# A change to a kernel

A Trainium2 kernel in Tile. Each change is traced through the code before it is run; then its result is given, and at the end why.

## The inputs

From the reference program:

~~~python
D_MODEL = 1024
BATCH = 1
SEQ = 512
DEPTH = 2
CHUNK = 64
Q_BLOCK = 128
N_A_LAYERS = DEPTH // 2
N_B_LAYERS = DEPTH - N_A_LAYERS
A_HEADS = 8
A_HEAD_DIM = D_MODEL // (2 * A_HEADS)
B_HEADS = 16
B_HEAD_DIM = D_MODEL // B_HEADS
LEFT_CHUNKS = 8
BAND_CHUNKS = LEFT_CHUNKS + 1
MAX_REL_DIST = 256
D_FF = -(-8 * D_MODEL // (3 * 256)) * 256
ROPE_THETA = 10000.0
LN_EPS = 1e-5
SUBLN_EPS = 1e-5
DEEPNORM_ALPHA = (2 * DEPTH) ** 0.25
DEEPNORM_BETA = (8 * DEPTH) ** -0.25
DEPTH_2 = 1
D_MIX = D_MODEL
D_A = D_MIX // 2
D_B = D_MIX - D_A
A_HEADS_2 = 4
A_BLOCK = 128
A_HEAD_DIM_2 = D_A // A_HEADS_2
B_HEADS_2 = 4
B_DK = D_B // 2
B_DV = D_B
B_HEAD_K = B_DK // B_HEADS_2
B_HEAD_V = B_DV // B_HEADS_2
B_GATE_RANK = 16
B_GATE_TAU = 16.0
D_FF_2 = 4 * D_MODEL
D_IN = 2 * D_A + 2 * B_DK + 2 * B_DV + B_GATE_RANK
EPS = 1e-6
_drawn_inputs = setup_inputs
def setup_inputs(seed=0):
    out = dict(first_inputs(seed))
    for name, value in second_inputs(seed + 1).items():
        if name != "x":
            out[name + "_2"] = value
    return out
def setup_inputs(seed=0):
    import zlib
    import numpy as np
    out = dict(_drawn_inputs(seed))
    spreads = {}
    factors = {'a_subln_g': 6.804,
     'b_rel_bias': 5.287,
     'gmlp_ln_g_2': 10.06,
     'gmlp_ln_b_2': 24.146,
     'gla_out_g_2': 2.927,
     'gmlp_bs_2': 3.905,
     'gmlp_out_g_2': 3.164}
    for name, (base, spread) in spreads.items():
        noise = np.random.default_rng([zlib.crc32(name.encode()), seed]).standard_normal(out[name].shape)
        drawn = base * np.exp(spread * noise) if base else spread * noise
        out[name] = __import__('jax').numpy.asarray(drawn.astype(out[name].dtype))
    for name, factor in factors.items():
        out[name] = (out[name] * factor).astype(out[name].dtype)
    return out
~~~

## The kernel

This version passes the check below.

~~~python
import math
from contextlib import ExitStack
import numpy as np
import concourse.bass as bass
import concourse.tile as tile
from concourse import mybir
from concourse._compat import with_exitstack
F32 = mybir.dt.float32
F32R = mybir.dt.float32r
AF = mybir.ActivationFunctionType
OP = mybir.AluOpType
AX = mybir.AxisListType
PE, SP = mybir.EngineType.PE, mybir.EngineType.SP
PSUM = bass.MemoryType.PSUM
S, D = 512, 1024
NT = S // 128
KT = D // 128
FF, FF2 = 2816, 4096
ALPHA = 4 ** 0.25
LAMBDA_INIT = 0.8 - 0.6 * math.exp(-0.3 * 0)
NEG = float(np.finfo(np.float32).min)
EPS_LN, EPS_2 = 1e-5, 1e-6
A_ORDER = (0, 8, 1, 2, 3, 9, 4, 5, 10, 6, 7, 11)
B_ORDER = A_ORDER
A_RATE, B_RATE = 3.7, 2.15
def _rope():
    inv = np.float32(10000.0) ** (-np.arange(0, 64, 2, dtype=np.float32) / np.float32(64))
    ang = inv[:, None].astype(np.float32) * np.arange(S, dtype=np.float32)[None, :]
    c, s = np.cos(ang).astype(np.float32), np.sin(ang).astype(np.float32)
    return np.concatenate([c, c, c, c]), np.concatenate([-s, s, -s, s])
class Weights:
    def __init__(self, nc, raw, pairs, specs, n_raw, n_pairs):
        self.nc, self.raw, self.pairs, self.specs = nc, raw, pairs, specs
        self.n_raw, self.n_pairs = n_raw, n_pairs
        self.loaded, self.split, self.released = 0, 0, 0
        self.r, self.p, self.extra = {}, {}, set()
    def load(self):
        i = self.loaded
        src, (a, b), n = self.specs[i]
        t = self.raw.tile([128, 1024], F32, name="wraw")
        v = t[:, :a * b].rearrange("p (a b) -> p a b", a=a)
        if n is not None:
            self.nc.gpsimd.memset(t[:, :a * b], 0.0)
            v = v[:, :, :n]
        self.nc.sync.dma_start(v, src)
        self.r[i] = t
        self.loaded += 1
    def _split(self, pool, steps=1):
        i = self.split
        while self.loaded <= i:
            self.load()
        _, (a, b), _ = self.specs[i]
        t = self.r.pop(i)
        hi = pool.tile([128, 1024], F32R, name="whi")
        lo = pool.tile([128, 1024], F32R, name="wlo")
        n = a * b // steps
        for s in range(steps):
            sl = slice(s * n, (s + 1) * n)
            self.nc.scalar.activation(hi[:, sl], t[:, sl], AF.Copy)
            self.nc.vector.tensor_tensor(lo[:, sl], t[:, sl], hi[:, sl].bitcast(F32), op=OP.subtract)
        self.p[i] = tuple(w[:, :a * b].rearrange("p (a b) -> p a b", a=a) for w in (hi, lo))
        self.split += 1
    def ahead(self, pool, n):
        for _ in range(n):
            self.extra.add(self.split)
            self._split(pool)
    def fill(self, steps=0):
        end = len(self.specs)
        if steps:
            return self._split(self.pairs, steps)
        while self.split < min(self.released + self.n_pairs + len(self.extra), end):
            self._split(self.pairs)
        while self.loaded < min(self.split + self.n_raw, end):
            self.load()
    def get(self, i):
        return self.p[i]
    def done(self, i):
        del self.p[i]
        assert i == self.released, (i, self.released)
        self.extra.discard(i)
        self.released += 1
        self.fill()
@with_exitstack
def body(ctx, tc, ins, out, stop=None, dbg=None):
    nc = tc.nc
    ts = lambda i: slice(i * 128, (i + 1) * 128)
    def bcast(src, n):
        return bass.AP(tensor=src.tensor, offset=src.offset, ap=[[0, 128], [1, n]])
    def cols(w, r0, nk, c0, n):
        ld = w.shape[-1]
        return bass.AP(tensor=w.tensor, offset=w.offset + r0 * ld + c0, ap=[[ld, 128], [128 * ld, nk], [1, n]])
    specs, at = [], {}
    def spec(key, w, r0, nk, c0, n, pad=None):
        at[key] = len(specs)
        specs.append((cols(w, r0, nk, c0, n), (nk, pad or n), n if pad else None))
    def rows(key, w, n):
        for k in range(n):
            spec((key, k), w, 128 * k, 1, 0, D)
    wqkv = ins["a_w_qkv"]
    for n in A_ORDER:
        if n < 8:
            spec(("aq", n), wqkv, 0, 8, 128 * n, 128)
            spec(("ak", n), wqkv, 0, 8, 1024 + 128 * n, 128)
        else:
            for s in range(2):
                spec(("av", n - 8, s), wqkv, 512 * s, 4, 2048 + 256 * (n - 8), 256)
    rows("awo", ins["a_w_o"], 8)
    def ffn_specs(l):
        w = ins["ffn_w_in"][l]
        for f in range(22):
            spec(("fg", l, f), w, 0, 8, 128 * f, 128)
            spec(("fu", l, f), w, 0, 8, FF + 128 * f, 128)
        rows(("fo", l), ins["ffn_w_out"][l], 22)
    ffn_specs(0)
    wkv, wq = ins["kv_w"], ins["b_w_q"]
    for n in B_ORDER:
        if n < 8:
            spec(("bq", n), wq, 0, 8, 128 * n, 128)
            spec(("bk", n), wkv, 0, 8, 128 * n, 128)
        else:
            for s in range(2):
                spec(("bv", n - 8, s), wkv, 512 * s, 4, 1024 + 256 * (n - 8), 256)
    rows("bwo", ins["b_w_o"], 8)
    ffn_specs(1)
    win = ins["w_in_2"]
    for n, c0 in (("zq", 1024), ("zk", 1280)):
        for f in range(2):
            spec((n, f), win, 0, 8, c0 + 128 * f, 128)
    spec("zlr", win, 0, 8, 2560, 16, 128)
    for n, c0 in (("zvb", 1536), ("zg", 2048), ("zv", 512), ("zu", 0)):
        for s in range(4):
            spec((n, s), win, 256 * s, 2, c0, 512)
    for k in (4, 5, 6, 7, 0, 1, 2, 3):
        spec(("wo2", k), ins["w_out_2"], 128 * k, 1, 0, D)
    for f in range(32):
        spec(("f1", f), ins["w_ff1_2"], 0, 8, 128 * f, 128)
    rows("f2", ins["w_ff2_2"], 32)
    const = ctx.enter_context(tc.tile_pool(name="const", bufs=1))
    raw = ctx.enter_context(tc.tile_pool(name="raw", bufs=3))
    pairs = ctx.enter_context(tc.tile_pool(name="pairs", bufs=5))
    small = ctx.enter_context(tc.tile_pool(name="small", bufs=4))
    psum = ctx.enter_context(tc.tile_pool(name="psum", bufs=8, space=PSUM))
    ctx.enter_context(tc.manual_schedule(engines={PE, SP}))
    x = [const.tile([128, D], F32, name=f"x{t}") for t in range(NT)]
    xh = const.tile([128, KT, S], F32R, name="xh")
    xl = const.tile([128, KT, S], F32R, name="xl")
    W = Weights(nc, raw, pairs, specs, 3, 5)
    def load_x(t):
        nc.sync.dma_start(x[t], ins["x"][0, ts(t), :])
    load_x(0)
    load_x(1)
    W.load()
    W.load()
    load_x(2)
    load_x(3)
    ident = const.tile([128, 128], F32, name="ident")
    nc.gpsimd.memset(ident, 1.0)
    nc.gpsimd.affine_select(ident, ident, pattern=[[-1, 128]], compare_op=OP.is_equal, fill=0.0, base=0,
                            channel_multiplier=1)
    ones = const.tile([128, 1], F32, name="ones")
    nc.vector.memset(ones, 1.0)
    mhalf = const.tile([128, 8], F32, name="mhalf")
    nc.vector.memset(mhalf, -0.5)
    gb = const.tile([128, 2, D], F32, name="gb")
    def rsqrt(r, v, scale, eps):
        n = v.shape[-1]
        u = small.tile([128, 8], F32, name="rs_in")
        nc.vector.tensor_scalar(u[:, :n], v, scale, eps, op0=OP.mult, op1=OP.add)
        nc.gpsimd.tensor_tensor(r, u[:, :n], mhalf[:, :n], op=OP.pow)
    def passes(ps, lhs, rhs, first, last, lsel, rsel):
        for n, (a, b) in enumerate(((0, 0), (0, 1), (1, 0))):
            nc.tensor.matmul(ps, lhs[a][lsel], rhs[b][rsel], start=first and n == 0, stop=last and n == 2)
    def bank(*shape):
        return psum.tile([128, *(shape or (512,))], F32, name="ps")
    def load_gb(g, b=None):
        nc.sync.dma_start(gb[:, 0], bcast(g, D))
        if b is not None:
            nc.sync.dma_start(gb[:, 1], bcast(b, D))
    def transposed(t, y=None):
        y = x[t] if y is None else y
        for c in range(2):
            p = bank(4, 128)
            for k in range(4):
                nc.tensor.transpose(p[:, k, :], y[:, ts(4 * c + k)], ident)
            hi, lo = (w[:, 4 * c:4 * c + 4, ts(t)] for w in (xh, xl))
            nc.scalar.activation(hi, p, AF.Copy)
            nc.vector.tensor_tensor(lo, p, hi.bitcast(F32), op=OP.subtract)
    def layer_norm(t, banks):
        st = small.tile([128, 8], F32, name="ln_st")
        for c in range(2):
            y = x[t][:, c * 512:(c + 1) * 512]
            nc.vector.scalar_tensor_tensor(y, y, ALPHA, banks[c], op0=OP.mult, op1=OP.add, accum_out=st[:, c:c + 1])
        nc.vector.tensor_scalar(st[:, 2:3], st[:, 0:1], st[:, 1:2], -1.0 / D, op0=OP.add, op1=OP.mult)
        for c in range(2):
            y = x[t][:, c * 512:(c + 1) * 512]
            nc.scalar.activation(banks[c], y, AF.Square, bias=st[:, 2:3], accum_out=st[:, 3 + c:4 + c])
        for c in range(2):
            sl = slice(c * 512, (c + 1) * 512)
            y = x[t][:, sl]
            nc.vector.scalar_tensor_tensor(y, y, st[:, 2:3], gb[:, 0, sl], op0=OP.add, op1=OP.mult)
        nc.vector.tensor_scalar(st[:, 5:6], st[:, 3:4], st[:, 4:5], 1.0 / D, op0=OP.add, op1=OP.mult)
        rsqrt(st[:, 6:7], st[:, 5:6], 1.0, EPS_LN)
        for c in range(2):
            sl = slice(c * 512, (c + 1) * 512)
            y = x[t][:, sl]
            nc.vector.scalar_tensor_tensor(y, y, st[:, 6:7], gb[:, 1, sl], op0=OP.mult, op1=OP.add)
    todo = {}
    def later(slot, f, *a):
        todo.setdefault(slot, []).append((f, a))
    def run_slots(stream=(), quota=None):
        stream, spent = list(stream), 0.0
        for slot in range(max(todo) + 1):
            units = []
            while stream and spent < quota(slot):
                cost, f = stream.pop(0)
                spent += cost
                units.append(f)
            parts = todo.get(slot, [])
            for n in range(max(len(parts), len(units))):
                if n < len(parts):
                    f, a = parts[n]
                    f(*a)
                if n < len(units):
                    units[n]()
        for _, f in stream:
            f()
        todo.clear()
    class Out:
        def __init__(self, key, order, operand):
            self.key, self.order, self.operand = key, list(order), operand
            self.banks, self.act = {}, {}
        def __call__(self, k, t):
            if t not in self.banks:
                self.banks[t] = [bank(), bank()]
            if k not in self.act:
                self.act[k] = self.operand(k)
            w = W.get(at[self.key, k])
            act = self.act[k]
            first, last = k == self.order[0], k == self.order[-1]
            for n, (a, b) in enumerate(((0, 0), (0, 1), (1, 0))):
                for c in range(2):
                    nc.tensor.matmul(self.banks[t][c], act[a][:, ts(t)], w[b][:, 0, c * 512:(c + 1) * 512],
                                     start=first and n == 0, stop=last and n == 2)
        def done(self, k):
            W.done(at[self.key, k])
    def out_phase(o, finish, after, tail, extra):
        head = o.order[:-tail]
        for n, k in enumerate(head):
            if extra and n == len(head) - W.n_pairs:
                W.ahead(*extra)
            for t in range(NT):
                o(k, t)
            o.done(k)
        for t in range(NT):
            for n, k in enumerate(o.order[-tail:]):
                o(k, t)
                if t == NT - 1:
                    o.done(k)
                if t >= 2 and n == tail // 2 - 1:
                    after(t - 2)
            finish(t, o.banks[t])
    def out_last(o, finish, after, early):
        for t in range(3):
            for n, k in enumerate(o.order[4:]):
                o(k, t)
                if t == 2 and n == 1:
                    after(0)
            finish(t, o.banks[t])
        ks = o.order if early == 3 else o.order[4:]
        for n, k in enumerate(ks):
            o(k, 3)
            o.done(k)
            if n == (2 if early == 3 else 1):
                after(1)
            if n == 6:
                after(2)
        finish(3, o.banks[3])
    def in_tiles(keys, evac, lead=0, tails=()):
        def run(key, p, a, b):
            w = W.get(at[key])
            for k in range(KT):
                passes(p[:, a:b], w, (xh, xl), k == 0, k == KT - 1, (slice(None), k), (slice(None), k, slice(a, b)))
        early = [bank() for _ in keys[:lead]]
        for n, key in enumerate(keys[:lead]):
            run(key, early[n], 0, 256)
            if n < len(tails):
                for f in tails[n]:
                    f()
        for n, key in enumerate(keys):
            p = early[n] if n < lead else bank()
            run(key, p, 256 if n < lead else 0, 512)
            W.done(at[key])
            evac(n, p)
    def part_project(key, state, part):
        if part == 0:
            state[key] = bank()
        p, w = state[key], W.get(at[key])
        for k in range(2 * part, 2 * part + 2):
            passes(p, w, (xh, xl), k == 0, k == KT - 1, (slice(None), k), (slice(None), k))
        if part == 3:
            W.done(at[key])
            return state.pop(key)
    def part_values(name, g, t, s, p):
        w = W.get(at[name, g, s])
        for k in range(4 * s, 4 * s + 4):
            passes(p, (xh, xl), w, k == 0, k == KT - 1, (slice(None), k, ts(t)), (slice(None), k % 4))
        if t == NT - 1:
            W.done(at[name, g, s])
    def projections(order, project, values):
        stream = []
        for n in order[1:]:
            if n < 8:
                stream += [(1.3, lambda n=n, w=w, c=c: project(n, w, c)) for w in range(2) for c in range(4)]
            else:
                stream += [(1.3, lambda g=n - 8, t=t, c=c: values(g, t, c)) for t in range(NT) for c in range(2)]
        return stream
    def attention_a(oT, wo):
        with ExitStack() as es:
            pool = lambda name, bufs, **kw: es.enter_context(tc.tile_pool(name=name, bufs=bufs, **kw))
            persist, work = pool("a_const", 1), pool("a_work", 2)
            cs = persist.tile([128, 2, S], F32, name="cs")
            lp = persist.tile([128, 4, 64], F32, name="lp")
            gcol = persist.tile([128, 1], F32, name="gcol")
            aT = tuple(persist.tile([128, 4, S], F32R, name=f"aT{q}") for q in "hl")
            lam = persist.tile([128, 4], F32, name="lam")
            def load_constants():
                nc.sync.dma_start(cs[:, 0], ins["rope_cos"])
                nc.sync.dma_start(cs[:, 1], ins["rope_sin"])
                nc.sync.dma_start(lp.rearrange("p a b -> p (a b)"), bcast(ins["a_lambda"], 256))
                nc.sync.dma_start(gcol, bass.AP(tensor=ins["a_subln_g"].tensor, offset=ins["a_subln_g"].offset,
                                                ap=[[1, 128], [1, 1]]))
            def constants():
                nc.vector.tensor_scalar(gcol, gcol, 1.0 - LAMBDA_INIT, None, op0=OP.mult)
                for m in range(2):
                    nc.vector.tensor_tensor(lp[:, 2 * m], lp[:, 2 * m], lp[:, 2 * m + 1], op=OP.mult)
                    nc.vector.tensor_reduce(lam[:, m:m + 1], lp[:, 2 * m], axis=AX.X, op=OP.add)
                nc.scalar.activation(lam[:, 0:2], lam[:, 0:2], AF.Exp)
                nc.vector.tensor_tensor(lam[:, 2:3], lam[:, 0:1], lam[:, 1:2], op=OP.subtract)
                nc.vector.tensor_scalar(lam[:, 3:4], lam[:, 2:3], LAMBDA_INIT, None, op0=OP.add)
                for a in aT:
                    nc.vector.memset(a[:, 3, 256:384].bitcast(F32), 0.0)
            qk, V, state = {}, {}, {}
            def rope(h, which, p):
                q, qs = x[3][:, :S], x[3][:, S:]
                r = work.tile([128, S], F32, name="r")
                nc.scalar.activation(q, p, AF.Copy)
                nc.vector.tensor_tensor(r, p, cs[:, 0], op=OP.mult)
                for g in range(4):
                    nc.scalar.dma_start(qs[32 * g:32 * g + 32], q[32 * (g ^ 1):32 * (g ^ 1) + 32])
                nc.gpsimd.tensor_tensor(qs, qs, cs[:, 1], op=OP.mult)
                nc.gpsimd.tensor_tensor(r, r, qs, op=OP.add)
                hi = work.tile([128, S], F32R, name=f"qkh{which}")
                lo = work.tile([128, S], F32R, name=f"qkl{which}")
                sc = 0.125 if which == 0 else 1.0
                nc.scalar.activation(hi, r, AF.Copy, scale=sc)
                nc.vector.scalar_tensor_tensor(lo, r, sc, hi.bitcast(F32), op0=OP.mult, op1=OP.subtract)
                qk[h, which] = (hi, lo)
            def project(h, which, part):
                p = part_project(("aq" if which == 0 else "ak", h), state, part)
                if p is not None:
                    rope(h, which, p)
            def values(g, t, c):
                if t == 0 and c == 0:
                    V[g] = tuple(work.tile([128, NT, 256], F32R, name=f"v{q}") for q in "hl")
                if t % 2 == 0 and c == 0:
                    state["v"] = bank(2, 256)
                p = state["v"]
                part_values("av", g, t, c, p[:, t % 2])
                if t % 2 == 1 and c == 1:
                    hi, lo = (v[:, t - 1:t + 1] for v in V[g])
                    nc.scalar.activation(hi, p, AF.Copy)
                    nc.vector.tensor_tensor(lo, p, hi.bitcast(F32), op=OP.subtract)
            soft = {}
            def scores(h, i):
                n = 128 * (i + 1)
                N = max(256, n)
                st = small.tile([128, 8], F32, name="a_st")
                e = x[(4 * h + i) % 3].rearrange("p (m k) -> p m k", m=2)
                ps = [bank(), bank()]
                for a, b in ((0, 0), (0, 1), (1, 0)):
                    for m in range(2):
                        sl = slice(64 * m, 64 * m + 64)
                        nc.tensor.matmul(ps[m][:, :N], qk[h, 0][a][sl, ts(i)], qk[h, 1][b][sl, :N],
                                         start=(a, b) == (0, 0), stop=a == 1)
                for m in range(2):
                    p = ps[m]
                    nc.vector.memset(p[0:64, n - 64:n], NEG)
                    nc.vector.tensor_reduce(st[:, m:m + 1], p[:, :n], axis=AX.X, op=OP.max, negate=True)
                    nc.scalar.activation(e[:, m, :n], p[:, :n], AF.Exp, bias=st[:, m:m + 1],
                                         accum_out=st[:, 2 + m:3 + m])
                nc.vector.reciprocal(st[:, 4:6], st[:, 2:4])
                nc.vector.tensor_tensor(st[:, 6:7], st[:, 5:6], lam[:, 3:4], op=OP.mult)
                nc.scalar.activation(e[:, 1, :n], e[:, 1, :n], AF.Copy, scale=st[:, 6:7])
                nc.vector.scalar_tensor_tensor(e[:, 0, :n], e[:, 0, :n], st[:, 4:5], e[:, 1, :n],
                                               op0=OP.mult, op1=OP.subtract)
                soft[h, i] = e
            def transposes(h, i):
                e = soft.pop((h, i))
                p = bank(4, 128)
                for j in range(i + 1):
                    nc.tensor.transpose(p[:, j], e[:, 0, ts(j)], ident)
                hi, lo = (a[:, 0:i + 1, ts(i)] for a in aT)
                nc.scalar.activation(hi, p[:, :i + 1], AF.Copy)
                nc.vector.tensor_tensor(lo, p[:, :i + 1], hi.bitcast(F32), op=OP.subtract)
            o_, ss = {}, {}
            def values_product(h):
                p = bank()
                for j in range(NT):
                    q0 = min(128 * j, 256)
                    passes(p[:, q0:], V[h // 2], aT, j == 0, j == NT - 1,
                           (slice(None), j, slice(128 * (h % 2), 128 * (h % 2) + 128)),
                           (slice(None), j, slice(q0, S)))
                o = work.tile([128, S], F32, name="a_o")
                sq = work.tile([128, S], F32, name="a_sq", bufs=1)
                nc.scalar.activation(o, p, AF.Copy)
                nc.scalar.activation(sq, o, AF.Square)
                o_[h] = (o, sq)
            def norm_sums(h):
                p = bank()
                for i in range(NT):
                    nc.tensor.matmul(p[:, i:i + 1], o_[h][1][:, ts(i)], ones, start=True, stop=True)
                r = small.tile([128, 4], F32, name="a_r")
                rsqrt(r, p[:, 0:4], 1.0 / 128, EPS_LN)
                ss[h] = r
            def norm_apply(h):
                p, o = bank(), o_[h][0]
                for i in range(NT):
                    nc.tensor.transpose(p[:, ts(i)], ss[h][:, i:i + 1].to_broadcast([128, 128]), ident)
                nc.vector.scalar_tensor_tensor(o, p, gcol, o, op0=OP.mult, op1=OP.mult)
                hi, lo = (w[:, h] for w in oT)
                nc.scalar.activation(hi, o, AF.Copy)
                nc.vector.tensor_tensor(lo, o, hi.bitcast(F32), op=OP.subtract)
            with tc.manual_schedule():
                transposed(0)
                transposed(1)
                W.fill(4)
                load_constants()
                W.fill()
            in_tiles([("aq", 0), ("ak", 0)], lambda n, p: rope(0, n, p), 2,
                     [[], [lambda: transposed(2), lambda: transposed(3), constants]])
            stream = projections(A_ORDER, project, values)
            stream += [(1.3, lambda k=k, t=t: wo(k, t)) for t in range(3) for k in range(4)]
            for _ in range(10):
                stream.pop(0)[1]()
            for h in range(8):
                for i in range(4):
                    later(4 * h + i, scores, h, i)
                    if i == 0 and h:
                        later(4 * h + 2, values_product, h - 1)
                    later(4 * h + i + 2, transposes, h, i)
                later(4 * h + 7, norm_sums, h)
                later(4 * h + 8, norm_apply, h)
            later(34, values_product, 7)
            run_slots(stream, lambda s: A_RATE * (s + 1) + 2.6)
    def splitter(pool, src):
        def operand(k):
            hi = pool.tile([128, S], F32R, name="sh")
            lo = pool.tile([128, S], F32R, name="sl")
            nc.scalar.activation(hi, src[:, k], AF.Copy)
            nc.vector.tensor_tensor(lo, src[:, k], hi.bitcast(F32), op=OP.subtract)
            return hi, lo
        return operand
    def ffn(l, tails, finish, after, extra):
        with tc.tile_pool(name="h", bufs=1) as hp, tc.tile_pool(name="hs", bufs=6) as hs, \
             tc.tile_pool(name="silu", bufs=2) as sp, tc.tile_pool(name="pairs_f", bufs=extra) as xp:
            h = hp.tile([128, 22, S], F32, name="h")
            gate = {}
            def evac(n, p):
                f = n // 2
                if n % 2 == 0:
                    gate[f] = sp.tile([128, S], F32, name="gate")
                    nc.scalar.activation(gate[f], p, AF.Silu)
                else:
                    nc.vector.tensor_tensor(h[:, f], p, gate.pop(f), op=OP.mult)
            keys = [k for f in range(22) for k in (("fg", l, f), ("fu", l, f))]
            in_tiles(keys, evac, 4, tails)
            load_gb(ins["ln_g"][l, 1], ins["ln_b"][l, 1])
            out_phase(Out(("fo", l), range(22), splitter(hs, h)), finish, after, 6, (xp, extra))
    def attention_b(oT, wo, tails):
        with ExitStack() as es:
            pool = lambda name, bufs, **kw: es.enter_context(tc.tile_pool(name=name, bufs=bufs, **kw))
            persist, work, dram = pool("b_const", 1), pool("b_work", 2), pool("b_dram", 1, space=bass.MemoryType.DRAM)
            ext = persist.tile([16, 640], F32, name="ext")
            tab = ins["b_rel_bias"]
            nc.gpsimd.dma_start(ext[:, 255:640], bass.AP(tensor=tab.tensor, offset=tab.offset, ap=[[513, 16], [1, 385]]))
            nc.vector.tensor_copy(ext[:, 0:255], ext[:, 255:256].to_broadcast([16, 255]))
            extd = dram.tile([16, 640], F32, name="extd")
            nc.gpsimd.dma_start(extd, ext)
            copies = dram.tile([16, 128, 640], F32, name="copies")
            aT = tuple(persist.tile([128, 4, S], F32R, name=f"aT{q}") for q in "hl")
            for a in aT:
                nc.vector.memset(a[:, 3, 256:384].bitcast(F32), 0.0)
            qk, V, bias, soft, state, o_ = {}, {}, {}, {}, {}, {}
            def load_bias(hd):
                t = work.tile([128, S], F32, name="bias", bufs=3)
                nc.gpsimd.dma_start(copies[hd], bass.AP(tensor=extd.tensor, offset=extd.offset + 640 * hd,
                                                        ap=[[0, 128], [1, 640]]))
                nc.gpsimd.dma_start(t, bass.AP(tensor=copies.tensor, offset=copies.offset + 128 * 640 * hd + 127,
                                               ap=[[639, 128], [1, S]]))
                nc.gpsimd.memset(t[0:64, 448:512], NEG)
                bias[hd] = t
            def split(j, which, p):
                hi = work.tile([128, S], F32R, name=f"qkh{which}")
                lo = work.tile([128, S], F32R, name=f"qkl{which}")
                sc = 0.125 if which == 0 else 1.0
                nc.scalar.activation(hi, p, AF.Copy, scale=sc)
                nc.vector.scalar_tensor_tensor(lo, p, sc, hi.bitcast(F32), op0=OP.mult, op1=OP.subtract)
                qk[j, which] = (hi, lo)
            def project(j, which, part):
                p = part_project(("bq" if which == 0 else "bk", j), state, part)
                if p is not None:
                    split(j, which, p)
            def values(g, t, c):
                if t == 0 and c == 0:
                    V[g] = work.tile([128, NT, 4, 2, 64], F32R, name="v")
                if t % 2 == 0 and c == 0:
                    state["v"] = bank(2, 256)
                p = state["v"]
                part_values("bv", g, t, c, p[:, t % 2])
                if t % 2 == 1 and c == 1:
                    for tt in range(2):
                        hi, lo = (V[g][:, t - 1 + tt, :, q] for q in range(2))
                        pv = p[:, tt].rearrange("p (h e) -> p h e", h=4)
                        nc.scalar.activation(hi, pv, AF.Copy)
                        nc.vector.tensor_tensor(lo, pv, hi.bitcast(F32), op=OP.subtract)
            def scores(hd, i):
                j, m = hd // 2, hd % 2
                n = 128 * (i + 1)
                N = max(256, n)
                st = small.tile([128, 4], F32, name="b_st")
                e = work.tile([128, S], F32, name="b_e", bufs=3)
                p = bank()
                sl = slice(64 * m, 64 * m + 64)
                passes(p[:, :N], qk[j, 0], qk[j, 1], True, True, (sl, ts(i)), (sl, slice(0, N)))
                nc.vector.tensor_tensor_reduce(e[:, :n], p[:, :n], bias[hd][:, S - n:], 1.0, NEG, OP.add, OP.max,
                                               st[:, 0:1])
                nc.vector.tensor_scalar(st[:, 1:2], st[:, 0:1], -1.0, None, op0=OP.mult)
                nc.scalar.activation(e[:, :n], e[:, :n], AF.Exp, bias=st[:, 1:2], accum_out=st[:, 2:3])
                nc.vector.reciprocal(st[:, 3:4], st[:, 2:3])
                nc.scalar.activation(e[:, :n], e[:, :n], AF.Copy, scale=st[:, 3:4])
                soft[hd, i] = e
            def transposes(hd, i):
                e = soft.pop((hd, i))
                p = bank(4, 128)
                for j in range(i + 1):
                    nc.tensor.transpose(p[:, j], e[:, ts(j)], ident)
                hi, lo = (a[:, 0:i + 1, ts(i)] for a in aT)
                nc.scalar.activation(hi, p[:, :i + 1], AF.Copy)
                nc.vector.tensor_tensor(lo, p[:, :i + 1], hi.bitcast(F32), op=OP.subtract)
            def values_product(hd):
                j, m = hd // 2, hd % 2
                p = bank()
                for kt in range(NT):
                    q0 = min(128 * kt, 256)
                    v = V[hd // 4][:, kt, hd % 4].rearrange("p q e -> p (q e)")
                    for q in range(2):
                        nc.tensor.matmul(p[:, q0:], v, aT[q][:, kt, q0:], start=kt == 0 and q == 0,
                                         stop=kt == NT - 1 and q == 1)
                if m == 0:
                    o_[j] = work.tile([128, S], F32, name="b_o", bufs=1)
                o, mine, other = o_[j], slice(64 * m, 64 * m + 64), slice(64 - 64 * m, 128 - 64 * m)
                nc.scalar.activation(o[mine], p[other], AF.Copy)
                nc.vector.tensor_tensor(o[mine], p[mine], o[mine], op=OP.add)
                if m == 1:
                    hi, lo = (w[:, j] for w in oT)
                    nc.scalar.activation(hi, o, AF.Copy)
                    nc.vector.tensor_tensor(lo, o, hi.bitcast(F32), op=OP.subtract)
            for hd in range(3):
                load_bias(hd)
            stream = projections(B_ORDER, project, values)
            stream += [(1.3, lambda k=k, t=t: wo(k, t)) for t in range(3) for k in range(4)]
            first = [stream.pop(0)[1] for _ in range(4)]
            in_tiles([("bq", 0), ("bk", 0)], lambda n, p: split(0, n, p), 2, [tails[0], [*first, *tails[-1]]])
            for _ in range(4):
                stream.pop(0)[1]()
            for hd in range(16):
                for i in range(4):
                    later(4 * hd + i, scores, hd, i)
                    if i == 0 and hd:
                        later(4 * hd + 2, values_product, hd - 1)
                    later(4 * hd + i + 2, transposes, hd, i)
                if hd + 3 < 16:
                    later(4 * hd + 4, load_bias, hd + 3)
            later(66, values_product, 15)
            run_slots(stream, lambda s: B_RATE * (s + 1) + 2.6)
    def rms(dst, src, g, eps):
        st = small.tile([128, 2], F32, name="rm_st")
        nc.scalar.activation(dst, src, AF.Square, accum_out=st[:, 0:1])
        rsqrt(st[:, 1:2], st[:, 0:1], 1.0 / D, eps)
        nc.vector.scalar_tensor_tensor(dst, src, st[:, 1:2], g, op0=OP.mult, op1=OP.mult)
    def add_rms(t, banks, g, m):
        st = small.tile([128, 4], F32, name="ar_st")
        for c in range(2):
            nc.scalar.activation(m[:, c * 512:(c + 1) * 512], banks[c], AF.Square, accum_out=st[:, c:c + 1])
        nc.vector.tensor_tensor(st[:, 2:3], st[:, 0:1], st[:, 1:2], op=OP.add)
        rsqrt(st[:, 3:4], st[:, 2:3], 1.0 / D, EPS_2)
        for c in range(2):
            sl = slice(c * 512, (c + 1) * 512)
            nc.vector.scalar_tensor_tensor(m[:, sl], banks[c], st[:, 3:4], g[:, sl], op0=OP.mult, op1=OP.mult)
            nc.vector.tensor_tensor(x[t][:, sl], x[t][:, sl], m[:, sl], op=OP.add)
    def mixers(mb, tails):
        wt = es2.enter_context(tc.tile_pool(name="m_const", bufs=1))
        load = lambda t, src, n: nc.gpsimd.dma_start(t, bcast(src, n))
        glng, glnb, goutg, boutg = (wt.tile([128, 512], F32, name=n) for n in ("glng", "glnb", "goutg", "boutg"))
        bs = wt.tile([128, 4], F32, name="bs")
        wT = tuple(wt.tile([128, 4, 128], F32R, name=f"wT{q}") for q in "hl")
        mask = wt.tile([128, 128], mybir.dt.uint32, name="mask")
        gw = wt.tile([16, 256], F32, name="gw")
        gbias = wt.tile([128, 2], F32, name="gbias")
        nc.gpsimd.dma_start(gw, ins["gla_gate_w_2"][0])
        nc.gpsimd.dma_start(gbias, bass.AP(tensor=ins["gla_gate_b_2"].tensor, offset=ins["gla_gate_b_2"].offset,
                                           ap=[[1, 128], [128, 2]]))
        chunks = lambda a: a.rearrange("p f (c k) -> p f c k", k=64)
        g_es = es2.enter_context(ExitStack())
        gp = g_es.enter_context(tc.tile_pool(name="gla", bufs=1))
        gw2 = g_es.enter_context(tc.tile_pool(name="gla_w", bufs=2))
        qe, ke, kd = (gp.tile([128, 2, S], F32, name=n) for n in ("qe", "ke", "kd"))
        dec = gp.tile([128, 2, 8], F32, name="dec")
        vb = gp.tile([128, NT, 512], F32, name="vb")
        kdT = gp.tile([128, NT, 256], F32, name="kdT")
        zlrT = gp.tile([16, S], F32, name="zlrT")
        def evac(n, p):
            if n < 2:
                nc.scalar.activation(qe[:, n], p, AF.Copy, scale=0.125)
            elif n < 4:
                nc.scalar.activation(ke[:, n - 2], p, AF.Copy)
            else:
                nc.scalar.activation(zlrT, p[0:16], AF.Copy)
        in_tiles([("zq", 0), ("zq", 1), ("zk", 0), ("zk", 1), "zlr"], evac, 4, tails)
        load(boutg, ins["gla_out_g_2"], 512)
        load(glng, ins["gmlp_ln_g_2"], 512)
        load(glnb, ins["gmlp_ln_b_2"], 512)
        load(goutg, ins["gmlp_out_g_2"], 512)
        nc.gpsimd.dma_start(bs, bass.AP(tensor=ins["gmlp_bs_2"].tensor, offset=ins["gmlp_bs_2"].offset,
                                        ap=[[1, 128], [128, 4]]))
        fm = gw2.tile([128, 128], F32, name="fm", bufs=1)
        nc.gpsimd.memset(fm, 1.0)
        nc.gpsimd.affine_select(fm, fm, pattern=[[1, 128]], compare_op=OP.is_ge, fill=0.0, base=0,
                                channel_multiplier=-1)
        nc.gpsimd.memset(fm[0:64, 64:128], 0.0)
        nc.vector.tensor_copy(mask, fm)
        gate_es = ExitStack()
        tp = gate_es.enter_context(tc.tile_pool(name="gate", bufs=1))
        def gates():
            reset = tp.tile([128, 512], F32, name="reset")
            nc.vector.memset(reset, 1.0)
            nc.vector.memset(reset.rearrange("p (c k) -> p c k", k=64)[:, :, 0:1], 0.0)
            A, B, C, E, F = (tp.tile([128, 2, S], F32, name=f"gt{n}") for n in "ABCEF")
            for f in range(2):
                p = bank()
                nc.tensor.matmul(p, gw[:, ts(f)], zlrT, start=True, stop=True)
                nc.vector.tensor_scalar(A[:, f], p, gbias[:, f:f + 1], 0.0, op0=OP.add, op1=OP.min)
                nc.vector.tensor_scalar(B[:, f], p, gbias[:, f:f + 1], 0.0, op0=OP.add, op1=OP.max)
            nc.vector.tensor_tensor(B, A, B, op=OP.subtract)
            nc.scalar.activation(B, B, AF.Exp)
            nc.scalar.activation(B, B, AF.Ln, bias=ones)
            nc.vector.tensor_tensor(A, A, B, op=OP.subtract)
            for f in range(2):
                nc.vector.tensor_tensor_scan(C[:, f], reset, A[:, f], 0.0, OP.mult, OP.add)
            last = chunks(C)[:, :, :, 63:64]
            nc.vector.tensor_tensor(chunks(A), chunks(C), last.to_broadcast([128, 2, 8, 64]), op=OP.subtract)
            nc.scalar.activation(B, C, AF.Exp, scale=0.0625)
            nc.scalar.activation(E, C, AF.Exp, scale=-0.0625)
            nc.scalar.activation(F, A, AF.Exp, scale=-0.0625)
            nc.scalar.activation(dec[:, :, :, None], last, AF.Exp, scale=0.0625)
            nc.vector.tensor_tensor(qe, qe, B, op=OP.mult)
            nc.vector.tensor_tensor(kd, ke, F, op=OP.mult)
            nc.vector.tensor_tensor(ke, ke, E, op=OP.mult)
        gates()
        gate_es.close()
        gp2 = g_es.enter_context(tc.tile_pool(name="gla2", bufs=1))
        sT = [gp2.tile([128, 2, 2, 128], F32, name=f"sT{t}") for t in range(NT)]
        states = gp2.tile([128, 8, 2, 128], F32, name="states")
        G = gp2.tile([128, NT, 512], F32, name="G")
        for t in range(NT):
            nc.vector.memset(sT[t], 0.0)
        def scores(t):
            for m in range(2):
                p = bank(2, 128)
                sl = slice(64 * m, 64 * m + 64)
                for f in range(2):
                    nc.tensor.matmul(p[:, f], ke[sl, f, ts(t)], qe[sl, f, ts(t)], start=True, stop=True)
                nc.vector.copy_predicated(sT[t][:, m], mask[:, None, :].to_broadcast([128, 2, 128]), p)
        def keys(t2):
            p = bank(2, 2, 128)
            for a in range(2):
                for f in range(2):
                    nc.tensor.transpose(p[:, a, f], kd[:, f, ts(2 * t2 + a)], ident)
            nc.scalar.activation(kdT[:, 2 * t2:2 * t2 + 2], p.rearrange("p a f k -> p a (f k)"), AF.Copy)
        def updates(t):
            for cc in range(2):
                c = 2 * t + cc
                if c == 7:
                    break
                p = bank(2, 128)
                sl = slice(64 * cc, 64 * cc + 64)
                for h in range(4):
                    nc.tensor.matmul(p[64 * (h % 2):64 * (h % 2) + 64, h // 2], kdT[sl, t, 64 * h:64 * h + 64],
                                     vb[sl, t, ts(h)], start=True, stop=True)
                if c == 0:
                    nc.scalar.activation(states[:, 1], p, AF.Copy)
                else:
                    for f in range(2):
                        nc.vector.scalar_tensor_tensor(states[:, c + 1, f], states[:, c, f], dec[:, f, c:c + 1],
                                                       p[:, f], op0=OP.mult, op1=OP.add)
        bt = {}
        def outputs(t):
            b = gw2.tile([128, 2, 2, 128], F32, name="bt")
            st = small.tile([128, 8], F32, name="g_st")
            for m in range(2):
                p = bank(2, 128)
                sl = slice(64 * m, 64 * m + 64)
                for f in range(2):
                    nc.tensor.matmul(p[:, f], sT[t][:, m, f], vb[:, t, ts(2 * f + m)], start=True, stop=False,
                                     skip_group_check=True)
                    for cc in range(2):
                        c = 2 * t + cc
                        if c:
                            nc.tensor.matmul(p[64 * cc:64 * cc + 64, f], qe[sl, f, 64 * c:64 * c + 64],
                                             states[sl, c, f], start=False, stop=cc == 1, skip_group_check=True)
                nc.scalar.activation(b[:, :, m], p, AF.Square)
                nc.vector.tensor_reduce(st[:, 2 * m:2 * m + 2], b[:, :, m], axis=AX.X, op=OP.add)
                rsqrt(st[:, 4 + 2 * m:6 + 2 * m], st[:, 2 * m:2 * m + 2], 1.0 / 128, EPS_2)
                for f in range(2):
                    nc.vector.scalar_tensor_tensor(b[:, f, m], p[:, f], st[:, 4 + 2 * m + f:5 + 2 * m + f],
                                                   G[:, t, ts(2 * f + m)], op0=OP.mult, op1=OP.mult)
            bt[t] = b
        def mix_transposed(t, src, dst, k0):
            p = bank(4, 128)
            for k in range(4):
                nc.tensor.transpose(p[:, k], src[:, ts(k)], ident)
            hi, lo = (w[:, k0:k0 + 4, ts(t)] for w in dst)
            nc.scalar.activation(hi, p, AF.Copy)
            nc.vector.tensor_tensor(lo, p, hi.bitcast(F32), op=OP.subtract)
        acc = {}
        def group(n, s, evac):
            if s == 0:
                acc[n] = [bank() for _ in range(NT)]
            w = W.get(at[n, s])
            for t in range(NT):
                for kk in range(2):
                    k = 2 * s + kk
                    passes(acc[n][t], (xh, xl), w, k == 0, k == KT - 1, (slice(None), k, ts(t)), (slice(None), kk))
                if s == 3:
                    evac(t, acc[n][t])
            W.done(at[n, s])
        def evac_vb(t, p):
            nc.scalar.activation(vb[:, t], p, AF.Copy)
        def evac_g(t, p):
            nc.scalar.activation(G[:, t], p, AF.Silu)
            nc.vector.tensor_tensor(G[:, t], G[:, t], boutg, op=OP.mult)
        M = {}
        def open_gmlp():
            g_es.close()
            mp = es2.enter_context(tc.tile_pool(name="gmlp", bufs=1))
            M["w"] = es2.enter_context(tc.tile_pool(name="gmlp_w", bufs=2))
            for n in ("u", "mx"):
                M[n] = mp.tile([128, NT, 512], F32, name="gm_" + n)
            M["v"] = tuple(mp.tile([128, NT, 512], F32R, name=f"gm_v{q}") for q in "hl")
        def spatial_weights():
            ws = M["w"].tile([128, 4, 128], F32, name="ws", bufs=1)
            nc.gpsimd.dma_start(ws, bass.AP(tensor=ins["gmlp_ws_2"].tensor, offset=ins["gmlp_ws_2"].offset,
                                            ap=[[128, 128], [128 * 128, 4], [1, 128]]))
            p = bank(4, 128)
            for h in range(4):
                nc.tensor.transpose(p[:, h], ws[:, h], ident)
            nc.vector.memset(p[64:128, :, 0:64], 0.0)
            nc.scalar.activation(wT[0], p, AF.Copy)
            nc.vector.tensor_tensor(wT[1], p, wT[0].bitcast(F32), op=OP.subtract)
        def evac_v(t, p):
            v = M["w"].tile([128, 512], F32, name="gv")
            st = small.tile([128, 6], F32, name="gv_st")
            mv = small.tile([128, 4], F32, name="gv_mv")
            nc.scalar.activation(v, p, AF.Gelu_apprx_tanh)
            nc.vector.bn_stats(st, v)
            nc.vector.bn_aggr(mv[:, 0:2], st)
            rsqrt(mv[:, 2:3], mv[:, 1:2], 1.0, EPS_2)
            nc.vector.scalar_tensor_tensor(v, v, mv[:, 0:1], glng, op0=OP.subtract, op1=OP.mult)
            nc.vector.scalar_tensor_tensor(v, v, mv[:, 2:3], glnb, op0=OP.mult, op1=OP.add)
            hi, lo = (w[:, t] for w in M["v"])
            nc.scalar.activation(hi, v, AF.Copy)
            nc.vector.tensor_tensor(lo, v, hi.bitcast(F32), op=OP.subtract)
        def spatial(h):
            p = bank(4, 128)
            passes(p, wT, M["v"], True, True, (slice(None), h), (slice(None), slice(None), ts(h)))
            nc.scalar.activation(M["mx"][:, :, ts(h)], p, AF.Identity, bias=bs[:, h:h + 1])
        gm = {}
        def evac_u(t, p):
            u, a = M["u"][:, t], M["mx"][:, t]
            nc.scalar.activation(u, p, AF.Gelu_apprx_tanh)
            nc.vector.tensor_tensor(a, u, a, op=OP.mult)
            st = small.tile([128, 2], F32, name="gu_st")
            nc.scalar.activation(u, a, AF.Square, accum_out=st[:, 0:1])
            rsqrt(st[:, 1:2], st[:, 0:1], 1.0 / 512, EPS_2)
            nc.vector.scalar_tensor_tensor(a, a, st[:, 1:2], goutg, op0=OP.mult, op1=OP.mult)
            gm[t] = a
        for g, (n, ev) in enumerate((("zvb", evac_vb), ("zg", evac_g), ("zv", evac_v), ("zu", evac_u))):
            for s in range(4):
                later(4 * g + s, group, n, s, ev)
        later(3, keys, 0)
        later(3, keys, 1)
        for t in range(NT):
            later(3 + t // 2, scores, t)
            later(4 + t // 2, updates, t)
        tr = lambda t: mix_transposed(t, bt[t].rearrange("p a b c -> p (a b c)"), mb, 0)
        for slot, f, t in ((8, outputs, 0), (8, outputs, 1), (9, tr, 0), (9, outputs, 2), (10, tr, 1), (10, outputs, 3),
                           (11, tr, 2), (11, tr, 3)):
            later(slot, f, t)
        todo[11] = [e for e in todo[11] if e[0] is not group] + [(open_gmlp, ())] + [e for e in todo[11] if e[0] is group]
        later(12, spatial_weights)
        for h in range(4):
            later(13 + h // 2, spatial, h)
        run_slots()
        def operand(k):
            return tuple(w[:, k - 4] for w in mb) if k >= 4 else (xh[:, k], xl[:, k])
        o = Out("wo2", (4, 5, 6, 7, 0, 1, 2, 3), operand)
        atr = lambda t: mix_transposed(t, gm[t], (xh, xl), 0)
        for k in o.order[:4]:
            o(k, 0)
        atr(0)
        atr(1)
        for k in o.order[:4]:
            o(k, 1)
        atr(2)
        atr(3)
        for t in (2, 3):
            for k in o.order[:4]:
                o(k, t)
                if t == 3:
                    o.done(k)
        return o
    def dump():
        for t in range(NT):
            nc.sync.dma_start(out[0, ts(t), :], x[t])
    def mixer_layer(l, attention, key, *a):
        with tc.tile_pool(name="oT", bufs=1) as op:
            oT = tuple(op.tile([128, 8, S], F32R, name=f"oT{q}") for q in "hl")
            o = Out(key, range(8), lambda k: tuple(w[:, k] for w in oT))
            attention(oT, o, *a)
            load_gb(ins["ln_g"][l, 0], ins["ln_b"][l, 0])
            if l == 0:
                for t in range(NT):
                    load_x(t)
            with tc.tile_pool(name="pairs_o", bufs=3) as xp:
                W.ahead(xp, 3)
                out_last(o, layer_norm, transposed, 3)
    T = transposed
    last = [[], [], [lambda: T(3)]]
    mixer_layer(0, attention_a, "awo")
    if stop == "a":
        return dump()
    ffn(0, last, layer_norm, T, 2)
    if stop == "f0":
        return dump()
    mixer_layer(1, attention_b, "bwo", [[lambda: T(2)], [lambda: T(3)]])
    if stop == "b":
        return dump()
    ys, y2 = {}, {}
    es2 = ctx.enter_context(ExitStack())
    yp = es2.enter_context(tc.tile_pool(name="y", bufs=2))
    g3 = es2.enter_context(tc.tile_pool(name="g3", bufs=1)).tile([128, D], F32, name="g3")
    def finish_f1(t, banks):
        layer_norm(t, banks)
        ys[t] = yp.tile([128, D], F32, name="y")
        rms(ys[t], x[t], g3, EPS_2)
    if stop == "f1":
        ffn(1, last, layer_norm, T, 1)
        return dump()
    nc.sync.dma_start(g3, bcast(ins["pre_mix_g_2"], D))
    after_f1 = lambda t: transposed(t, ys[t])
    ffn(1, last, finish_f1, after_f1, 1)
    mb = tuple(es2.enter_context(tc.tile_pool(name="mb" + q, bufs=1)).tile([128, 4, S], F32R, name="mb" + q)
               for q in "hl")
    wo2 = mixers(mb, [[lambda: after_f1(2)], [], [lambda: after_f1(3)]])
    es2.close()
    es3 = ctx.enter_context(ExitStack())
    yp2 = es3.enter_context(tc.tile_pool(name="y2", bufs=2))
    load_gb(ins["post_mix_g_2"], ins["pre_ff_g_2"])
    def finish_mix(t, banks):
        ys[t] = yp2.tile([128, D], F32, name="y")
        add_rms(t, banks, gb[:, 0], ys[t])
        rms(ys[t], x[t], gb[:, 1], EPS_2)
    after_mix = lambda t: transposed(t, ys[t])
    out_last(wo2, finish_mix, after_mix, 4)
    if stop == "mix":
        return dump()
    hp = es3.enter_context(tc.tile_pool(name="h2", bufs=1))
    hs = es3.enter_context(tc.tile_pool(name="hs2", bufs=5))
    h = hp.tile([128, 32, S], F32, name="h2")
    def evac_f1(n, p):
        nc.scalar.activation(h[:, n], p, AF.Relu)
        nc.vector.tensor_tensor(h[:, n], h[:, n], h[:, n], op=OP.mult)
    in_tiles([("f1", f) for f in range(32)], evac_f1, 4, [[lambda: after_mix(2)], [], [lambda: after_mix(3)]])
    nc.sync.dma_start(gb[:, 0], bcast(ins["post_ff_g_2"], D))
    def finish_ff(t, banks):
        add_rms(t, banks, gb[:, 0], yp2.tile([128, D], F32, name="y"))
        nc.scalar.dma_start(out[0, ts(t), :], x[t])
    out_phase(Out("f2", range(32), splitter(hs, h)), finish_ff, lambda t: None, 4, None)
_INS = ["x", "a_w_qkv", "a_lambda", "a_subln_g", "a_w_o", "kv_w", "b_w_q", "b_rel_bias", "b_w_o", "ln_g", "ln_b",
        "ffn_w_in", "ffn_w_out", "pre_mix_g_2", "w_in_2", "gmlp_ln_g_2", "gmlp_ln_b_2", "gmlp_ws_2", "gmlp_bs_2",
        "gmlp_out_g_2", "gla_gate_w_2", "gla_gate_b_2", "gla_out_g_2", "w_out_2", "post_mix_g_2", "pre_ff_g_2",
        "w_ff1_2", "w_ff2_2", "post_ff_g_2"]
def kernel(**inputs):
    import concourse.bacc as _bacc
    import concourse.tile as _tile
    from concourse.bass_utils import run_bass_kernel_spmd as _run
    nc = _bacc.Bacc("TRN2", target_bir_lowering=False, num_devices=1)
    arrays = {n: np.ascontiguousarray(inputs[n]) for n in _INS}
    arrays["rope_cos"], arrays["rope_sin"] = _rope()
    ins = {n: nc.dram_tensor("in_" + n, a.shape, mybir.dt.from_np(a.dtype), kind="ExternalInput").ap()
           for n, a in arrays.items()}
    out = nc.dram_tensor("out_0", (1, S, D), F32, kind="ExternalOutput").ap()
    with _tile.TileContext(nc) as tc:
        body(tc, ins, out)
    r = _run(nc, [{"in_" + n: a for n, a in arrays.items()}], core_ids=[0])
    return r.results[0]["out_0"]
~~~

## The check

Each version is built for the chip and then run in the instruction-level simulator with its race detector on. The run must end, and the outputs must be finite and agree with the reference within bounds. A version can fail by a data race, a semaphore race, a deadlock, NaN or inf, wrong values, a read of memory that it has not written, or a refusal by the build. The simulator fills memory that was never written with NaN and refuses most reads of bytes that still belong to an earlier tile. Tile gives a tile its slot at its first write; tiles of one tag take their slots in the order in which the code first writes them, while other ready work may be reordered; a deadlock over slots is found when the kernel is built. The race detector takes semaphore waits and drains, with what follows from them, as order. Queue order serves between TensorE's matmuls and transposes, except in the row-tile case below; on another engine it does not order a compute instruction's write after an earlier compute instruction's read, whatever the distance. It also counts as data races, when nothing orders them, two engines on one PSUM bank and 32-partition quadrant, reads included; two matmuls from different row tiles of one tiling mode into one bank and quadrant; and two Pool instructions in which different Q7 cores both read or both write the same 16 partitions, the cores being counted from each operand's start partition. A wait on an engine's compute instruction covers its earlier compute instructions. Most reads of SBUF or PSUM bytes last written under another tensor's name are refused, padding included.

## Change 1, to the kernel above

~~~diff
--- before.py
+++ after.py
@@ -22,7 +22,7 @@
 EPS_LN, EPS_2 = 1e-5, 1e-6
 A_ORDER = (0, 8, 1, 2, 3, 9, 4, 5, 10, 6, 7, 11)
 B_ORDER = A_ORDER
-A_RATE, B_RATE = 3.7, 2.15
+A_RATE, B_RATE = (3.4, 29, 2.0), (1.85, 55, 1.2)
 def _rope():
     inv = np.float32(10000.0) ** (-np.arange(0, 64, 2, dtype=np.float32) / np.float32(64))
     ang = inv[:, None].astype(np.float32) * np.arange(S, dtype=np.float32)[None, :]
@@ -207,11 +207,12 @@
     todo = {}
     def later(slot, f, *a):
         todo.setdefault(slot, []).append((f, a))
-    def run_slots(stream=(), quota=None):
-        stream, spent = list(stream), 0.0
+    def run_slots(stream=(), rate=(0, 0, 0)):
+        stream, spent, quota = list(stream), 0.0, 0.0
         for slot in range(max(todo) + 1):
+            quota += rate[0] if slot < rate[1] else rate[2]
             units = []
-            while stream and spent < quota(slot):
+            while stream and spent < quota:
                 cost, f = stream.pop(0)
                 spent += cost
                 units.append(f)
@@ -451,7 +452,7 @@
                 later(4 * h + 7, norm_sums, h)
                 later(4 * h + 8, norm_apply, h)
             later(34, values_product, 7)
-            run_slots(stream, lambda s: A_RATE * (s + 1) + 2.6)
+            run_slots(stream, A_RATE)
     def splitter(pool, src):
         def operand(k):
             hi = pool.tile([128, S], F32R, name="sh")
@@ -582,7 +583,7 @@
                 if hd + 3 < 16:
                     later(4 * hd + 4, load_bias, hd + 3)
             later(66, values_product, 15)
-            run_slots(stream, lambda s: B_RATE * (s + 1) + 2.6)
+            run_slots(stream, B_RATE)
     def rms(dst, src, g, eps):
         st = small.tile([128, 2], F32, name="rm_st")
         nc.scalar.activation(dst, src, AF.Square, accum_out=st[:, 0:1])
@@ -626,7 +627,7 @@
                 nc.scalar.activation(ke[:, n - 2], p, AF.Copy)
             else:
                 nc.scalar.activation(zlrT, p[0:16], AF.Copy)
-        in_tiles([("zq", 0), ("zq", 1), ("zk", 0), ("zk", 1), "zlr"], evac, 4, tails)
+        in_tiles([("zq", 0), ("zq", 1), ("zk", 0), ("zk", 1), "zlr"], evac, 5, tails)
         load(boutg, ins["gla_out_g_2"], 512)
         load(glng, ins["gmlp_ln_g_2"], 512)
         load(glnb, ins["gmlp_ln_b_2"], 512)
@@ -871,7 +872,7 @@
     ffn(1, last, finish_f1, after_f1, 1)
     mb = tuple(es2.enter_context(tc.tile_pool(name="mb" + q, bufs=1)).tile([128, 4, S], F32R, name="mb" + q)
                for q in "hl")
-    wo2 = mixers(mb, [[lambda: after_f1(2)], [], [lambda: after_f1(3)]])
+    wo2 = mixers(mb, [[], [lambda: after_f1(2)], [], [lambda: after_f1(3)]])
     es2.close()
     es3 = ctx.enter_context(ExitStack())
     yp2 = es3.enter_context(tc.tile_pool(name="y2", bufs=2))
@@ -890,7 +891,7 @@
     def evac_f1(n, p):
         nc.scalar.activation(h[:, n], p, AF.Relu)
         nc.vector.tensor_tensor(h[:, n], h[:, n], h[:, n], op=OP.mult)
-    in_tiles([("f1", f) for f in range(32)], evac_f1, 4, [[lambda: after_mix(2)], [], [lambda: after_mix(3)]])
+    in_tiles([("f1", f) for f in range(32)], evac_f1, 5, [[], [lambda: after_mix(2)], [], [], [lambda: after_mix(3)]])
     nc.sync.dma_start(gb[:, 0], bcast(ins["post_ff_g_2"], D))
     def finish_ff(t, banks):
         add_rms(t, banks, gb[:, 0], yp2.tile([128, D], F32, name="y"))
~~~

### Trace

1. The hunks, in the diff's order.
 - `A_RATE, B_RATE` become triples (rate, break slot, later rate).
 - `run_slots` accumulates `quota` per slot and drops the `+ 2.6` head start. It governs how many stream units are traced before each slot part, and with them the order on TensorE and the tags `ps`, `qkh*`, `v*` and the weight pairs.
 - attention_a and attention_b pass the triples.
 - In mixers, `in_tiles` gets lead 5 instead of 4, so there are five early `ps` banks and five weight pairs held.
 - The tails of mixers move to keys 1 and 3.
 - The f1 `in_tiles` gets lead 5, with tails at keys 1 and 4.

2. Stream layout. `projections` gives 8 units for each entry of order[1:] = 8,1,2,3,9,4,5,10,6,7,11. Numbered g, these are: item 8 = 0-7, item 1 = 8-15, item 2 = 16-23, item 3 = 24-31, item 9 = 32-39, item 4 = 40-47, item 5 = 48-55, item 10 = 56-63, item 6 = 64-71, item 7 = 72-79, item 11 = 80-87, wo = 88-99. Each unit costs 1.3. By the end of a slot, ceil(quota/1.3) units have been issued.

3. Attention A: 10 units are popped first. Are the projections traced before `scores(h, 0)` at slot 4h?
 - Head 1 needs 6; slots 0-3 give 13.6/1.3, so 11.
 - Head 2 needs 14; slot 7 gives 21.
 - Head 3 needs 22; slot 11 gives 32.
 - Head 4 needs 38; slot 15 gives 54.4/1.3, so 42.
 - Head 5 needs 46; slot 19 gives 53.
 - Head 6 needs 62; slot 23 gives 81.6/1.3 = 62.8, so 63.
 - Head 7 needs 70; slot 27 gives 74.
 All are in time, head 6 by one unit.

4. Attention A, values. `values_product(h - 1)` stands at slot 4h+2 and reads `V[(h - 1) // 2]`.
 - V[1] is first read at slot 14 and needs 30 units; slot 13 gives 47.6/1.3, so 37.
 - V[2] is first read at slot 22 and needs 54; slot 21 gives 74.8/1.3, so 58.
 - V[3] is first read at slot 30 and needs 78. Slots 0-28 give 98.6 and slot 29 makes 100.6; 77 units cost 100.1, which is below 100.6, so the 78th is issued in slot 29.
 That is exact but sufficient. The wo units start in slot 30, after `norm_apply(3)` at slot 20. The third pair of Out banks opens only in slot 35, later than before, so pressure on the eight banks falls. The one leftover unit is issued by `for _, f in stream: f()`.

5. Attention B: 4 units go into `first` and 4 more are popped, 8 in all, which is the whole of item 8 (V[0]). Pair j must be ready by slot 8j.
 - j=1 needs 8; slot 7 gives 12.
 - j=2 needs 16; 23 are issued.
 - j=3 needs 24; 35 are issued.
 - j=4 needs 40; slot 31 gives 59.2/1.3, so 46.
 - j=5 needs 48; 57 are issued.
 - j=6 needs 64; slot 47 gives 88.8/1.3, so 69.
 - j=7 needs 72; slot 55 gives 102.95/1.3, so 80.
 No `qk` key is missing.

6. Attention B, values. `later(4 * hd + 2, values_product, hd - 1)` reads `V[hd // 4]` of its own argument. Head 4 is at slot 22 and needs item 9 complete, which is 40-8 = 32 units. Slot 21 has quota 40.7; 31 units cost 40.3, so the 32nd is issued. That is in time.

7. Head 8 is at slot 38 (hd = 9) and needs item 10 complete: 64-8 = 56 units. The quota at slot 37 is 38*1.85 = 70.3. After 54 units spent is 70.2, so the 55th is issued and spent becomes 71.5, which stops the loop. Slot 38 has quota 72.15, so one unit, the 56th, is taken there. Which comes first in the slot, this unit or the product? The inner loop runs `f(*a)` of parts[n] and then `units[n]()`. Into todo[38], hd = 9 puts values_product(8), then transposes(9,0), then scores(9,2). The last transposes of hd = 8 is at slot 37 and its `load_bias` at slot 36, so nothing precedes. `values_product(8)` is part 0 and is traced before the unit.

8. What does the missing unit write? It is `values(2, 3, 1)`. Only at `t % 2 == 1 and c == 1` are `V[g][:, t - 1 + tt]` written, so this unit is the sole writer of `V[2][:, 2]` and `V[2][:, 3]`. `values_product(8)` reads `V[2][:, kt, 0]` for kt 0 to 3. The name V[2] exists since t=0, so Python raises no KeyError. The reads at kt = 2 and 3 therefore come before their only write, and no dependency on that write can arise: Tile derives dependencies from traced order, and the later write merely waits for this read. The tile is the third of tag `v` with two bufs, so its slot is one an earlier `v` tile held (V[0] or V[1]), and these bytes still carry that tile's data.

9. Head 12 is at slot 54 (hd = 13) and needs 80 units. The quota at slot 53 is 99.9, so 77 are issued; slot 54 reaches 101.75 and 79. `V[3][:, 2:4]` is written by the 80th, in slot 55. The same fault occurs again, and wider.

10. Lead 5 in mixers: `get` of the fifth key needs five pairs split without a release. `fill` splits to `released + n_pairs + len(extra)` with n_pairs 5, so the fifth is there. Five early banks leave three for the Out banks of t=3 and the transposes. Those are emptied by ScalarE and VectorE without later PE work. The early halves read columns 0:256 only, written by after_f1(0) and after_f1(1) inside out_phase, and both tails precede the second halves. All five keys are below lead, so each gets its 256:512 half. This closes.

11. Lead 5 for f1: the list has five tails, and `n < len(tails)` reaches index 4, so after_mix(3) is traced before columns 256:512 are read. The `y` tag keeps its order. Bank use is again five plus transients. This closes too.

12. Weighing: the first fault met is in attention B at slot 38, where TensorE reads V[2] tiles 2 and 3 before anything has written them. It follows from trace order, so it holds on every schedule. It should show as a refused read of bytes belonging to an earlier tile, ahead of any value comparison. NaN or wrong values would be the form only if such a read were let through. Neither a race nor a deadlock is expected before it.

Verdict before the run: it reads memory that it has not written, or goes out of bounds (chance of passing: 3 in 100).

### Result

The version read memory that it had not written, or went out of bounds.

~~~text
RuntimeError: Attempt to read data for sbuf tensor v_6690 (id: 701) accessed memory that's potentially conflicting with
  - v_5351 (line 516, id: 547)
~~~

## Trying a fix

Steps 7 and 8 found it: `v_6690`, from line 516, is `V[2]`, read by `values_product(8)` before its last unit; `v_5351` is the earlier `v` tile holding that slot. A repair by the rate alone must issue 56 units by slot 37 and step 9's 80 by slot 53, which needs a rate above 102.7/54.

~~~diff
--- before.py
+++ after.py
@@ -23,5 +23,5 @@
 A_ORDER = (0, 8, 1, 2, 3, 9, 4, 5, 10, 6, 7, 11)
 B_ORDER = A_ORDER
-A_RATE, B_RATE = (3.4, 29, 2.0), (1.85, 55, 1.2)
+A_RATE, B_RATE = (3.4, 29, 2.0), (1.95, 55, 1.2)
 def _rope():
     inv = np.float32(10000.0) ** (-np.arange(0, 64, 2, dtype=np.float32) / np.float32(64))
~~~

At 1.95 the quotas 42.9, 74.1 and 105.3 at slots 21, 37 and 53 admit 33, 57 and 81 units against 32, 56 and 80 needed. The quota stays below that of the passing version, so reuse of the two `v` and `qkh*` buffers is not forced earlier. The third Out pair opens in slot 60. Attention A keeps its one-unit margins. A hidden fault could remain in the five-bank leads, where the counts close. Chance of passing: 90 in 100.

The patched version passed the check.

The pass confirms that the fault is gone: each write of `V` is now traced before its read. The patch cures it and gives up part of the lowered B rate; restoring the `+ 2.6` at 1.85 would leave slot 53 at 102.5, short of 102.7. "Attention A keeps its one-unit margins" is false for V[3]: slot 29 issues exactly the 78 needed. The leads of 5 passed only together with the rest. The patched version was not run on a chip.

## Why change 1 failed

The rule comes from the code, the check's text and the message: dependencies follow traced order, and most reads of another tile's bytes, this one included, are refused. Before the change 2.15 and the `+ 2.6` protected these lines: 84.3, or 65 units, after slot 37. On a chip (not run), nothing makes the read wait for its write, so TensorE would multiply by an earlier group's values: real harm.

The trace in hindsight. The verdict before the run was right, and by the true cause. Step 7 decided it: 55 units against 56, with the product as part 0 of slot 38. Step 8 followed it correctly to the sole writer of tiles 2 and 3 and to the reused slot.

Step 9 holds too: its second fault also stands in the failing code, with 79 units by the end of slot 54 against 80. The patched version does not have it, since it has at least 81 by slot 53 (81 units cost exactly the quota there, so rounding can only add one).

The close margins of attention A, 78 units against 78 by the end of slot 29 and 63 against 62 by the end of slot 23, and both leads of 5 remain in the patched version, which settles those doubts for the check.

To carry over. When a change alters the rate at which a producer stream is interleaved with slotted consumers, compute the units issued before each consumer's slot for every operand group, values as well as projections, and see whether a part or a unit is traced first inside the slot.
